# A change to a kernel

A Trainium2 kernel in raw Bass. Each change is traced through the code before it is run; then its result is given, and at the end why.

## The inputs

From the reference program:

~~~python
D_MODEL = 1024
BATCH = 1
SEQ = 128
DEPTH = 2
DEC_BATCH = 1
DEC_SEQ = 512
PAST_LEN = 128
GRID_W = 64
POOL_WINDOWS = (2, 4, 8, 16)
POOL_GROUPS = 4
POOL_GC = 128
POOL_WIDTH = POOL_GROUPS * POOL_GC
NA_HEADS = 8
NA_HEAD_DIM = 64
NA_WIDTH = NA_HEADS * NA_HEAD_DIM
NA_WIN_ROWS = 8
NA_WIN_COLS = 16
MLA_HEADS = 8
MLA_NOPE_DIM = 64
MLA_ROPE_DIM = 32
MLA_V_DIM = 64
MLA_QK_DIM = MLA_NOPE_DIM + MLA_ROPE_DIM
MLA_Q_LORA = 384
MLA_KV_LORA = 256
MLA_WIDTH = MLA_HEADS * MLA_V_DIM
N_BRANCHES = 3
BRANCH_WIDTH = 512
IN_SPLIT_SIZES = (POOL_WIDTH, NA_WIDTH, NA_WIDTH, NA_WIDTH, MLA_Q_LORA, MLA_KV_LORA, MLA_ROPE_DIM, N_BRANCHES * D_MODEL)
IN_COLS = POOL_WIDTH + 3 * NA_WIDTH + MLA_Q_LORA + MLA_KV_LORA + MLA_ROPE_DIM + N_BRANCHES * D_MODEL
N_GROUPS = 4
EXPERTS_PER_GROUP = 4
N_EXPERTS = N_GROUPS * EXPERTS_PER_GROUP
TOP_K = 2
EXPERT_FF = 256
ROPE_BASE = 10000.0
EPS = 1e-6
Q_BLOCK = 128
NEG_INF = -1e30
kernel_name = 'hybrid_diffusion_prefix_step'
~~~

The reference program's inputs, by name, type and shape:

~~~text
x_prompt: float32 [1, 128, 1024]
x_sample: float32 [1, 512, 1024]
cache_na_k: float32 [1, 2, 128, 8, 64]
cache_na_v: float32 [1, 2, 128, 8, 64]
cache_mla_ckv: float32 [1, 2, 128, 256]
cache_mla_kpe: float32 [1, 2, 128, 32]
c: float32 [1, 1024]
c_ctx: float32 [1024]
w_mod: float32 [2, 1024, 6144]
b_mod: float32 [2, 6144]
g_pre_mix: float32 [2, 1024]
g_post_mix: float32 [2, 1024]
g_pre_ffn: float32 [2, 1024]
g_post_ffn: float32 [2, 1024]
w_in: float32 [2, 1024, 5792]
w_pool: float32 [2, 4, 128, 128]
pool_scale: float32 [2, 512]
na_rpb: float32 [2, 8, 15, 31]
mla_q_norm: float32 [2, 384]
mla_w_uq: float32 [2, 384, 768]
mla_kv_norm: float32 [2, 256]
mla_w_ukv: float32 [2, 256, 1024]
w_branch: float32 [2, 3, 512, 1024]
w_out: float32 [2, 1024, 1024]
w_group_router: float32 [2, 1024, 4]
w_expert_router: float32 [2, 1024, 16]
w_exp_gate: float32 [2, 16, 1024, 256]
w_exp_up: float32 [2, 16, 1024, 256]
w_exp_down: float32 [2, 16, 256, 1024]
~~~

## The kernel

This version passes the check below. Parts that the changes do not touch are left out, as marked.

~~~python
import concourse.bass as bass
# ... lines 2 to 7 stand in the diff
AX_X = mybir.AxisListType.X
ds = bass.ds
P = 128
D = 1024
KD = D // P
N_CTX, N_LAT = 128, 512
T = N_CTX + N_LAT
TT = T // P
N_CACHE = 128
KEYS = T + N_CACHE
KT = KEYS // P
DEPTH = 2
GW = 64
ROWS = N_LAT // GW
WIN = 16
NH, HD = 8, 64
NM = NH * HD // P
RD = 32
QKD = HD + RD
QL, KVL = 384, 256
QT, KVT = QL // P, KVL // P
LOW = QL + KVL + RD
# ... lines 30 to 34 left out
FF = 256
# ... lines 36 to 39 left out
C_AT, L_AT = 8, 8 + N_CTX + 16
BLOCK = P
# ... lines 42 to 45 left out
U_AT, NQ_AT, NK_AT, NV_AT, LOW_AT, G_AT = 0, 512, 1024, 1536, 2048, 2048 + LOW
NPAIR = 3
NSLOT = 3
SLOT = 4096
LAG_PT, LAG_PV = 2, 3
def attention_steps():
    return [(h, t) for h in range(NH) for t in range(TT)]
# ... lines 53 to 56 left out
N_IN = 6
# ... lines 58 to 60 left out
        ("cnt", 0), ("mod", 10), ("mod", 11)]
def mod_before(n):
# ... lines 63 to 69 stand in the diff
        if t:
            jobs.append(("lowt", t - 1))
    jobs.append(("lowt", TT - 1))
    def attention(kind):
        units = attention_steps()
        for i in range(len(units) + LAG_PV):
# ... lines 76 to 79 left out
            if 0 <= i - LAG_PT < len(units):
                jobs.append((kind + "t", i - LAG_PT))
    attention("na")
    jobs += [("vm", t) for t in range(KT)] + [("kn", h) for h in range(NH)] + [("qm", h) for h in range(NH)]
    attention("ml")
    jobs += [("pool", g) for g in range(NM)]
# ... lines 86 to 100 stand in the diff
                     pool_scale, rpb_rows, q_norm, kv_norm, w_uq, w_ukv, w_branch, w_out, w_router,
                     w_gate, w_up, w_down, consts, zeros,
                     x_res, o_nk_t, o_nv, o_ckv_t, o_kpe):
    jobs, chunks = plan_jobs(), plan_chunks()
    PAIR_OF = {key: i % NPAIR for i, key in enumerate(jobs)}
    USE_OF = {key: i // NPAIR + 1 for i, key in enumerate(jobs)}
    SLOT_OF = {key: i % NSLOT for i, (key, _) in enumerate(chunks)}
    FILL_OF = {key: i // NSLOT + 1 for i, (key, _) in enumerate(chunks)}
    with ExitStack() as ctx:
        sems = []
        def sem(name):
            s = ctx.enter_context(nc.semaphore(name))
            sems.append(s)
# ... lines 114 to 130 stand in the diff
        router_sb = sb("router_sb", [P, KD * (NG + NE)])
        cols = sb("cols", [P, 2 * KD + NM + QT + KVT + 4])
        ids = sb("ids", [P, 64], U32)
        def view(buf, at, n, **kw):
            v = buf[:, at:at + n]
            if kw:
# ... lines 137 to 142 stand in the diff
        hb = view(pp, 0, 2 * D, a=2)
        h_t = view(hT, 0, KD * T, k=KD)
        nqT = view(r1, 0, NQ_W, m=NM)
        tb = view(r1, NQ_W, T_W, h=NH)
        nkT = view(r1, NQ_W + T_W, NK_W, m=NM)
        nv = view(r1, NQ_W + T_W + NK_W, NV_W, t=KT)
# ... lines 149 to 153 left out
        ckvT = view(low_t, QT * T, KVT * KEYS, k=KVT)
        ltm = view(low_tm, 0, 2 * LOW, a=2)
        probs = [view(pp, 0, T), view(pp, T, T), view(low_tm, 0, T)]
        probT = [view(pp, 2 * T, T), view(pp, 3 * T, T)]
        yT = [None, view(ysT, 0, NM * T, m=NM), view(ysT, NM * T, NM * T, m=NM)]
# ... lines 159 to 176 stand in the diff
        aux = [aux_na] * 4 + [aux_ml] * 2 + [view(low_tm, 0, 1024), view(low_t, 2 * D, 1024)] * 3
        modst = [st_in] * N_IN + [view(r1, tail, 512), view(pp, 2 * D, 512)] * 3
        w13 = [view(ring, (1 - s) * 6144, 4096) for s in range(2)]
        w2s = [view(ring, (1 - s) * 6144 + 4096, 2048) for s in range(2)]
        pro_w = [view(ring, i * SLOT, SLOT, k=KD) for i in range(3)] + [view(r1, 0, SLOT, k=KD)]
        pro_aux = view(r1, SLOT, 4 * 1024, a=4)
# ... lines 183 to 194 stand in the diff
            where[name] = (at, at + n)
            at += n
# ... lines 197 to 216 left out
        LG = NG + NE
# ... lines 218 to 235 left out
        src_id = [ids[:, 60:61], ids[:, 61:62]]
        src_ids = sb("src_ids", [P, NB], U32)[:, :]
# ... lines 238 to 243 stand in the diff
        h2_rows = nc.dram_tensor("h2_rows", [T, D], F32).ap()
        slot_token = nc.dram_tensor("slot_token", [NB * BLOCK, 1], U32).ap()
# ... lines 246 to 253 left out
        filled = [sem(f"filled{i}") for i in range(NPAIR)]
        freed = [sem(f"freed{i}") for i in range(NPAIR)]
        landed = [sem(f"landed{i}") for i in range(NSLOT)]
        aux_in = [sem(f"aux_in{i}") for i in range(2)]
        mod_row, bc_in, x_in = sem("mod_row"), sem("bc_in"), [sem(f"x_in{i}") for i in range(TT)]
        mod_stored = [sem(f"mod_stored{i}") for i in range(2)]
        bias_in, bias_masked, caches_in, small_in, kpe_in = (sem(n) for n in ("bias_in", "bias_masked", "caches_in", "small_in", "kpe_in"))
        pooled, pool_step, kpe_copied = (sem(n) for n in ("pooled", "pool_step", "kpe_copied"))
# ... lines 262 to 267 stand in the diff
        biased, exped, scaled, pv_done, o_freed = (sem(n) for n in ("biased", "exped", "scaled", "pv_done", "o_freed"))
        merged, x2_in, gb_in, bc2_in = sem("merged"), sem("x2_in"), sem("gb_in"), sem("bc2_in")
        x2_new, h2_ready, h2_stored = sem("x2_new"), sem("h2_ready"), sem("h2_stored")
        routed_a, routed_b, chosen, slots_ready, list_in, blocks_ready = (
            sem(n) for n in ("routed_a", "routed_b", "chosen", "slots_ready", "list_in", "blocks_ready"))
        scattered, id_ready, ran_on = sem("scattered"), sem("id_ready"), sem("ran_on")
        xg_in = [sem(f"xg_in{i}") for i in range(2)]
        picked = [sem(f"picked{i}") for i in range(TT)]
# ... lines 276 to 279 left out
        yo_stored = [sem(f"yo_stored{i}") for i in range(2)]
        mixed, x_stored, sq3, ms3, root3 = (sem(n) for n in ("mixed", "x_stored", "sq3", "ms3", "root3"))
        def pair_for(eng, key):
            if USE_OF[key] > 1:
                eng.wait_ge(freed[PAIR_OF[key]], USE_OF[key] - 1)
            return pair[PAIR_OF[key]]
        def await_job(eng, key):
            eng.wait_ge(filled[PAIR_OF[key]], USE_OF[key])
# ... lines 288 to 293 stand in the diff
        @block.sync
        def _(sp):
            sp.dma_start(cst[:, :], consts).then_inc(consts_in, 16)
            sp.dma_start(cvraw, c_t).then_inc(cv_in, 16)
            for i in range(4):
                sp.dma_start(pro_w[i], w_mod[0, :, i * 512:(i + 1) * 512].rearrange("(k p) n -> p k n", p=P)).then_inc(pro_in[i], 16)
            sp.dma_start(pro_aux[0:2], mod_aux[0, 0:4].rearrange("b r n -> r b n")).then_inc(pro_aux_in, 16)
            sp.dma_start(x_res, x0).then_inc(x_copied, 16)
            sp.wait_ge(pro_rows, 4)
            sp.dma_start(mod_rows[:, 0:4 * 512].rearrange("r (b n) -> r b n", b=4), pro_st[0:2]).then_inc(pro_stored, 16)
            with sp.Fori(0, DEPTH) as L:
                def src(key):
# ... lines 306 to 311 left out
                    if kind in ("u", "nq", "nk", "nv"):
                        c0 = {"u": U_AT, "nq": NQ_AT, "nk": NK_AT, "nv": NV_AT}[kind]
                        return wl[:, :, c0:c0 + 512]
                    if kind == "low":
                        c0 = LOW_AT + key[1] * (LOW // 2)
# ... lines 317 to 321 left out
                    if kind == "gate":
                        c0 = G_AT + key[2] * D + key[1] * 512
# ... lines 324 to 337 left out
                sp.wait_ge(pro_stored, 16)
                for g in range(2):
                    for i, c0 in enumerate((D, 0)):
                        sp.dma_start(bc1[g][:, i, :], mod_rows[g:g + 1, c0:c0 + D].partition_broadcast(P)).then_inc(bc_in, 16)
                sp.wait_ge(x_in[TT - 1], 16)
                h2_out = h2_rows.rearrange("(t p) d -> p t d", p=P)
# ... lines 344 to 350 stand in the diff
                        n = key[1]
# ... lines 352 to 363 stand in the diff
                    k, n = s.shape[1], s.shape[2]
                    dst = view(ring, SLOT_OF[key] * SLOT, k * n, k=k)
                    sp.dma_start(dst, s).then_inc(landed[SLOT_OF[key]], 16)
                for t in range(TT):
                    sp.wait_ge(h2_ready, t + 1)
                    sp.dma_start(h2_out[:, t, :], h2[:, t, :]).then_inc(h2_stored, 16)
                sp.wait_ge(scattered, 32 * TT)
# ... lines 371 to 397 left out
        def _(act):
# ... lines 399 to 401 left out
            with act.Fori(0, DEPTH) as L:
                def layer(t):
                    return t[ds(L, 1)]
                steps = [0]
                def chain(ins):
                    ins.then_inc(act_step, 1)
                    steps[0] += 1
                    act.wait_ge(act_step, steps[0])
                for t in range(TT):
                    act.dma_start(xt[:, t, :], x_res[t * P:(t + 1) * P, :]).then_inc(x_in[t], 16)
                act.dma_start(cols[:, 2 * KD:2 * KD + NM], layer(pool_scale).rearrange("a p n -> p (a n)")).then_inc(small_in, 16)
                act.dma_start(lown[:, 0:QT], layer(q_norm).rearrange("a p n -> p (a n)")).then_inc(small_in, 16)
# ... lines 414 to 419 stand in the diff
                                         ACT.Square, accum_out=ss[:, t:t + 1]).then_inc(sq_ready, 1)
                    act.wait_ge(ms_ready, t + 1)
                    nc.scalar.activation(rs[:, t:t + 1], rs[:, t:t + 1], ACT.Sqrt).then_inc(root_ready, 1)
# ... lines 423 to 448 stand in the diff
                                         accum_out=ss2[:, 2 * t:2 * t + 1])
                    nc.scalar.activation(pp[:, QL:QL + KVL], ps[:, LMID + QL:LMID + QL + KVL], ACT.Square,
                                         accum_out=ss2[:, 2 * t + 1:2 * t + 2]).then_inc(low_sq, 1)
                    if t >= 2:
                        await_job(act, ("lowt", t - 2))
# ... lines 454 to 463 left out
                units = attention_steps()
                def attention(kind, base):
                    for i in range(len(units) + LAG_PV):
# ... lines 467 to 473 left out
                        if i < len(units):
# ... lines 475 to 480 left out
                            else:
# ... lines 482 to 484 left out
                                nc.scalar.activation(probs[i % 3][:, 0:n], ps[:, MID:MID + n], ACT.Exp,
                                                     bias=negms[i % 3], scale=1.0 if kind == "na" else QKD ** -0.5,
                                                     accum_out=rsums[i % 3])\
                                    .then_inc(freed[PAIR_OF[(kind + "s", i)]], 1)
                attention("na", 0)
                act.wait_ge(caches_out, 48)
                for t in range(KT):
                    ps = await_job(act, ("vm", t))
                    nc.scalar.copy(vm[:, t, :], ps[:, 0:512]).then_inc(freed[PAIR_OF[("vm", t)]], 1)
                for h in range(NH):
# ... lines 495 to 506 stand in the diff
                    ps = await_job(act, ("gate", m, n))
                    if i >= 2:
# ... lines 509 to 515 stand in the diff
                def tail_transposed(t):
                    ps = await_job(act, ("ht", t))
                    if t >= 2:
                        await_job(act, ("lg", t - 2))
                    nc.scalar.copy(h2T[:, t % 2, :], ps[:, :]).then_inc(freed[PAIR_OF[("ht", t)]], 1)
# ... lines 521 to 523 left out
                for t in range(TT):
                    ps = await_job(act, ("y", t))
                    if t >= 2:
                        act.wait_ge(x2_new, t - 1)
                    nc.scalar.activation(yb[:, t % 2, :], ps[:, :], ACT.Square, accum_out=ss[:, t:t + 1]).then_inc(sq3, 1)
                    root(t, 2 * t + 1)
# ... lines 530 to 536 stand in the diff
                        tail_transposed(t - 1)
                tail_transposed(TT - 1)
# ... lines 539 to 542 left out
                await_mod_stored(act, N_IN)
# ... lines 544 to 576 left out
        def _(dve):
# ... lines 578 to 588 left out
            with dve.Fori(0, DEPTH) as L:
# ... lines 590 to 594 left out
                def mod_rows_of(n):
                    ps = await_job(dve, ("mod", n))
                    dve.wait_ge(aux_in[n % 2], 16 * (n // 2 + 1))
                    if mod_before(n) is not None:
                        await_mod_stored(dve, mod_before(n))
                    one = 1.0 if MODS[n][0] // 2 in (1, 4) else 0.0
                    V.scalar_tensor_tensor(out=modst[n][0:2], in0=ps[0:2, 0:512], scalar=one, in1=aux[n][0:2, 0:512],
# ... lines 602 to 607 stand in the diff
                    dve.wait_ge(root_ready, t + 1)
                    link(V.reciprocal(rstd[:, t:t + 1], rs[:, t:t + 1]))
# ... lines 610 to 613 left out
                    if t >= 2:
                        await_job(dve, ("xt", t - 2))
# ... lines 616 to 630 stand in the diff
                    tok = slice(t * P, (t + 1) * P)
                    V.tensor_tensor(cqT[:, :, tok], ps[:, 0:QL].rearrange("p (k c) -> p k c", k=QT),
                                    lown[:, 0:QT].unsqueeze(2).to_broadcast([P, QT, P]), ALU.mult)
                    V.tensor_tensor(ckvT[:, :, tok], ps[:, QL:QL + KVL].rearrange("p (k c) -> p k c", k=KVT),
                                    lown[:, QT:QT + KVT].unsqueeze(2).to_broadcast([P, KVT, P]), ALU.mult)
                    V.tensor_copy(kpeT[HD:QKD, tok], ps[HD:QKD, QL + KVL:QL + KVL + P])\
                        .then_inc(freed[PAIR_OF[("lowt", t)]], 1)
                dve.wait_ge(small_in, 80)
                for t in range(TT):
# ... lines 640 to 648 left out
                    last = V.tensor_scalar(tm[:, QL:QL + KVL], tm[:, QL:QL + KVL], rstd2[:, 2 * t + 1:2 * t + 2],
                                           None, ALU.mult)
                    if t:
# ... lines 652 to 658 left out
                        last = V.tensor_tensor(kp, kp, rot, ALU.add)
# ... lines 660 to 663 left out
                units = attention_steps()
# ... lines 665 to 714 left out
                for h in range(NH):
# ... lines 716 to 719 left out
                    V.tensor_tensor(qT[HD:QKD, h, N_CTX:T], ps[HD:QKD, lat], const("rope")[HD:QKD], ALU.mult)
                    V.tensor_tensor(swapped[HD:QKD], ps[QKD:P, lat], const("rope")[QKD:P], ALU.mult)\
                        .then_inc(freed[PAIR_OF[("qm", h)]], 1)
                    await_read(dve, ("qm", h))
                    V.tensor_tensor(qT[HD:QKD, h, N_CTX:T], qT[HD:QKD, h, N_CTX:T], swapped[HD:QKD], ALU.add)\
# ... lines 725 to 730 stand in the diff
                    out = mergedT[:, m, :] if n == 0 else prod[:, i % 2, :]
                    V.tensor_tensor(out, ps[:, MID:MID + T], sig[:, i % 2, :], ALU.mult)\
                        .then_inc(freed[PAIR_OF[("branch", m, n)]], 1)
                    if n:
                        await_read(dve, ("branch", m, n))
# ... lines 736 to 741 stand in the diff
                    dve.wait_ge(root3, count)
                    link(V.reciprocal(rstd[:, t:t + 1], rs[:, t:t + 1]))
                def logits(t):
                    ps = await_job(dve, ("lg", t))
                    V.tensor_copy(lg[:, t, :], ps[:, 0:LG]).then_inc(freed[PAIR_OF[("lg", t)]], 1)
                dve.wait_ge(gb_in, 32)
                dve.wait_ge(x2_in, 16)
# ... lines 749 to 819 left out
                for t in range(TT):
                    last = V.scalar_tensor_tensor(out=slots[:, t, :], in0=blk_start, scalar=float(BLOCK),
# ... lines 822 to 880 left out
        def _(pool):
            G = nc.gpsimd
            G.memset(src_ids, 0).then_inc(ids_zeroed, 1)
            pool.wait_ge(ids_zeroed, 1)
# ... lines 885 to 891 stand in the diff
                pool.dma_start(full[b], zeros).then_inc(rows_zeroed, 16)
            pool.wait_ge(consts_in, 16)
            with pool.Fori(0, DEPTH) as L:
                steps = [0]
                def link(ins):
# ... lines 897 to 908 stand in the diff
                    link(G.tensor_tensor(sum_a[:, 1:PADT], u[:, 0:PADT - 1], u[:, 1:PADT], ALU.add))
                    cur, nxt, lo, hi = sum_a, sum_b, 1, PADT
                    for d in (1, 2, 4)[:g]:
                        link(G.tensor_tensor(nxt[:, lo + d:hi - d], cur[:, lo:hi - 2 * d], cur[:, lo + 2 * d:hi], ALU.add))
                        cur, nxt, lo, hi = nxt, cur, lo + d, hi - d
                    link(G.tensor_scalar(nxt[:, C_AT:L_AT + N_LAT], cur[:, C_AT:L_AT + N_LAT], 1.0 / w, None, ALU.mult))
                    for i, (a, b) in enumerate(((C_AT, L_AT), (C_AT + N_CTX - 8, L_AT + N_LAT - 8))):
                        for c in (a, b):
                            ins = G.tensor_tensor(nxt[:, c:c + 8], nxt[:, c:c + 8], edge[:, g, i, :], ALU.mult)
                    link(ins)
                    G.tensor_tensor(u[:, C_AT:L_AT + N_LAT], nxt[:, C_AT:L_AT + N_LAT], u[:, C_AT:L_AT + N_LAT],
                                    ALU.subtract).then_inc(pooled, 1)
                    pool.wait_ge(pooled, g + 1)
                await_job(pool, ("vm", 0))
                await_read(pool, ("lowt", TT - 1))
# ... lines 924 to 929 stand in the diff
                                            tok_ids[:, i % TT:i % TT + 1], None).then_inc(scattered, 16)
                pool.wait_ge(list_in, 16)
# ... lines 932 to 959 left out
        def _(pe):
            pe.wait_ge(cv_ready, 1)
            pe.wait_ge(consts_in, 16)
            for i in range(4):
                pe.wait_ge(pro_in[i], 16)
                for k in range(KD):
                    last = nc.tensor.matmul(pair[i // 2][0:2, (i % 2) * 512:(i % 2 + 1) * 512], cvec[:, k, :],
# ... lines 967 to 969 left out
            with pe.Fori(0, DEPTH) as L:
                def chunk(key, k, n):
                    pe.wait_ge(landed[SLOT_OF[key]], 16 * FILL_OF[key])
                    return view(ring, SLOT_OF[key] * SLOT, k * n, k=k)
                def mm(out, lhsT, rhs, first, last):
                    return nc.tensor.matmul(out, lhsT, rhs, start=first, stop=last, skip_group_check=True)
                def channels(key, w, c0, kt, rhs, width, at_, rows=P):
                    ps = pair_for(pe, key)
                    half = width // 2
                    for j in range(2):
                        for k in range(kt):
# ... lines 981 to 986 stand in the diff
                        for k in range(kt):
                            last = mm(ps[:, a:a + n], lhs[:, k, t * P:(t + 1) * P], w[:, k, :], k == 0, k == kt - 1)
                    last.then_inc(filled[PAIR_OF[key]], 1)
                def turned(key, pieces):
                    ps = pair_for(pe, key)
                    for s, a in pieces:
                        last = nc.tensor.transpose(ps[0:s.shape[1], a:a + P], s, ident)
                    last.then_inc(filled[PAIR_OF[key]], 1)
                def modulate(n):
                    w = chunk(("mod", n), KD, 512)
                    ps = pair_for(pe, ("mod", n))
                    for k in range(KD):
                        last = mm(ps[0:2, 0:512], cvec[:, k, :], w[:, k, :], k == 0, k == KD - 1)
                    last.then_inc(filled[PAIR_OF[("mod", n)]], 1)
# ... lines 1001 to 1019 stand in the diff
                    tm = ltm[:, t % 2, :]
                    pieces = [(tm[:, k * P:(k + 1) * P], k * P) for k in range(QT + KVT)]
                    pieces.append((tm[:, QL + KVL - HD:LOW], QL + KVL))
                    turned(("lowt", t), pieces)
# ... lines 1024 to 1028 left out
                units = attention_steps()
                def attention(kind, base):
                    n_pairs = NM * (kind == "ml")
                    def scores(i):
# ... lines 1033 to 1039 left out
                        if t == 0:
                            last = mm(ps[:, MID:MID + P], q, k[:, 0:P], True, True)
                        else:
                            for j in range(2):
                                last = mm(ps[:, MID + j * (T // 2):MID + (j + 1) * (T // 2)], q,
                                          k[:, P + j * (T // 2):P + (j + 1) * (T // 2)], True, True)
                        last.then_inc(filled[PAIR_OF[(kind + "s", i)]], 1)
                    def transposes(i):
# ... lines 1048 to 1050 left out
                        for j in range(n):
                            last = nc.tensor.transpose(ps[:, j * P:(j + 1) * P], probs[i % 3][:, j * P:(j + 1) * P], ident)
                        last.then_inc(filled[PAIR_OF[(kind + "t", i)]], 1)
                    def values(i):
# ... lines 1055 to 1061 left out
                        for j, kt in enumerate(keys):
                            last = mm(opair[p0:p0 + HD, t * P:(t + 1) * P], v[:, kt, h * HD:(h + 1) * HD],
# ... lines 1064 to 1092 left out
                for g in range(NM):
                    ps = pair_for(pe, ("pool", g))
                    wg = wpool_sb[:, g * P:(g + 1) * P]
                    mm(ps[:, 1024 - T:512], wg, u_pad[:, g, C_AT:C_AT + N_CTX], True, True)
                    mm(ps[:, 512:1024], wg, u_pad[:, g, L_AT:L_AT + N_LAT], True, True)\
# ... lines 1098 to 1106 stand in the diff
                        pe.wait_ge(o_freed, 2 * NM)
                    channels(("branch", m, n), wb, (m % 4) * P, NM, yT[n], T, MID)
                pe.wait_ge(merged, KD)
                wa, wb = chunk(("out", 0), KD, 512), chunk(("out", 1), KD, 512)
# ... lines 1111 to 1115 left out
                def tail_logits(t):
                    await_read(pe, ("ht", t))
                    ps = pair_for(pe, ("lg", t))
                    for k in range(KD):
                        last = mm(ps[:, 0:LG], h2T[:, t % 2, k * P:(k + 1) * P], router_sb[:, k * LG:(k + 1) * LG],
# ... lines 1121 to 1140 left out
                def gathered(b, s, rnd):
                    pe.wait_ge(xg_in[s], rnd * 16 + 16)
                    pe.wait_ge(t_freed, b + 1)
                    for k in range(KD):
                        last = nc.tensor.transpose(pair[0][:, k * P:(k + 1) * P], xg[:, s, k * P:(k + 1) * P], ident)
                    last.then_inc(t_filled, 1)
                def up(b, s, rnd):
# ... lines 1148 to 1150 left out
                    for j in range(2 * FT):
                        w = w13[s][:, (j // FT) * 2048:(j // FT + 1) * 2048].rearrange("p (k f) -> p k f", k=KD)
                        for k in range(KD):
                            last = mm(pair[1][:, s * 512 + j * P:s * 512 + (j + 1) * P],
# ... lines 1155 to 1157 left out
                def down(b, s, rnd):
# ... lines 1159 to 1162 left out
                    for j in range(2):
                        for k in range(FT):
                            last = mm(out[:, j * 512:(j + 1) * 512], hid[:, s, k * P:(k + 1) * P],
# ... lines 1166 to 1222 left out
    c0 = np.clip(np.arange(GW) - WIN // 2, 0, GW - WIN)
# ... lines 1224 to 1263 left out
~~~

## The check

Each version is built for the chip and then run in the instruction-level simulator with its race detector on. The run must end, and the outputs must be finite and agree with the reference within bounds. A version can fail by a data race, a semaphore race, a deadlock, NaN or inf, wrong values, a read of memory that it has not written, or a refusal by the build. The simulator fills memory that was never written with NaN and refuses most reads of bytes that still belong to an earlier tile.

## Change 1, to the kernel above

~~~diff
--- before.py
+++ after.py
@@ -2,6 +2,7 @@
 from concourse import mybir
 from contextlib import ExitStack
 F32 = mybir.dt.float32
+F32R = mybir.dt.float32r
 U32 = mybir.dt.uint32
 ALU = mybir.AluOpType
 ACT = mybir.ActivationFunctionType
@@ -63,7 +64,7 @@
     return n - 1 if n < N_IN else n - 2 if n >= N_IN + 2 else None
 def plan_jobs():
     jobs = [("xt", t) for t in range(TT)]
-    jobs += [("nk", m) for m in range(NM)] + [("nv", t) for t in range(TT)]
+    jobs += [("nk", m) for m in range(NM)] + [("nv", a, t) for a in range(2) for t in range(TT)]
     jobs += [("nq", m) for m in range(NM)] + [("u", m) for m in range(NM)]
     for t in range(TT):
         jobs.append(("low", t))
@@ -86,15 +87,20 @@
     for m, n in MERGE:
         jobs += [("gate", m, n), ("branch", m, n)]
     return jobs + TAIL
+HALVES = [(("nk",), a, ("nk", 2 * a + 1)) for a in range(2)] + [(("nv",), a, ("nv", a, TT - 1)) for a in range(2)]
+HALVES += [((kind,), a, (kind, 2 * a + 1)) for kind in ("nq", "u") for a in range(2)]
+N_WIN = len(HALVES)
+HALVES += [(("gate", c, n), a, ("gate", 4 * c + 2 * a + 1, n)) for c in range(2) for n in range(3) for a in range(2)]
+HALF_OF = {(key, a): i for i, (key, a, _) in enumerate(HALVES)}
 def plan_chunks():
     def mods(a, b):
         return [(("mod", n), ("mod", n)) for n in range(a, b)]
-    chunks = [(("nk",), ("nk", NM - 1)), (("nv",), ("nv", TT - 1)), (("nq",), ("nq", NM - 1)), (("u",), ("u", NM - 1))]
+    chunks = [((kind,), None) for kind in ("nk", "nv", "nq", "u")]
     chunks += [(("low", 0), ("low", TT - 1)), (("low", 1), ("low", TT - 1))]
     chunks += mods(0, 4) + [(("ukv",), ("kn", NH - 1)), (("uq",), ("qm", NH - 1))] + mods(4, N_IN)
     for c in range(2):
         for n in range(3):
-            chunks += [(("gate", c, n), ("gate", 4 * c + 3, n)), (("branch", c, n), ("branch", 4 * c + 3, n))]
+            chunks += [(("gate", c, n), None), (("branch", c, n), ("branch", 4 * c + 3, n))]
     chunks += [(("out", 0), ("y", TT - 1)), (("out", 1), ("y", TT - 1))] + mods(N_IN, NMOD)
     return chunks
 def bass_hybrid_step(nc, x0, k_cache_t, v_cache, ckv_cache_t, kpe_cache_t, c_t, mod_aux, w_mod, w_in, w_pool,
@@ -114,17 +120,21 @@
             return s
         def sb(name, shape, dt=F32):
             return ctx.enter_context(nc.sbuf_tensor(name, shape, dt))
+        def twins(name, n):
+            with nc.sbuf_tensor(name + "_r", [P, n], F32R) as as_r:
+                pass
+            return sb(name, [P, n]), as_r
         ring = sb("ring", [P, NSLOT * SLOT])
         hT = sb("hT", [P, KD * T])
-        ysT = sb("ysT", [P, 2 * NM * T])
+        ysT, ysT_r = twins("ysT", 2 * NM * T)
         NQ_W, T_W, NK_W, NV_W = NM * T, NH * DR * GW, NM * KEYS, KT * 512
         R1_W = NQ_W + T_W + NK_W + NV_W
-        r1 = sb("r1", [P, R1_W])
-        pp = sb("pp", [P, 4 * T])
-        low_t = sb("low_t", [P, QT * T + KVT * KEYS])
-        low_tm = sb("low_tm", [P, 2 * LOW])
+        r1, r1_r = twins("r1", R1_W)
+        PART = KD * 256
+        mid, mid_r = twins("mid", 4 * PART)
+        LOW_W = QT * T + KVT * KEYS
+        assert LOW_W + KEYS + 2 * LOW + 4 * T <= 4 * PART
         u_sb = sb("u_sb", [P, NM * PADT])
-        kpeT = sb("kpeT", [P, KEYS])
         cst = sb("cst", [P, consts.shape[1]])
         small = sb("small", [P, 1000])
         wpool_sb = sb("wpool_sb", [P, NM * P])
@@ -137,6 +147,14 @@
                 (name, size), = kw.items()
                 v = v.rearrange(f"p ({name} z) -> p {name} z", **{name: size})
             return v
+        low_t = view(mid, 0, LOW_W)
+        kpeT = view(mid, LOW_W, KEYS)
+        low_tm = view(mid, LOW_W + KEYS, 2 * LOW)
+        pp = view(mid, LOW_W + KEYS + 2 * LOW, 4 * T)
+        w_high = [view(mid_r, 2 * i * PART, PART, k=KD) for i in range(2)]
+        w_low = [view(mid_r, (2 * i + 1) * PART, PART, k=KD) for i in range(2)]
+        h_high, h_low = view(ysT_r, 0, TT * D, t=TT), view(r1_r, NQ_W, TT * D, t=TT)
+        g_high, g_low = view(r1_r, 0, KD * T, k=KD), view(r1_r, KD * T, KD * T, k=KD)
         xt = view(ysT, 0, TT * D, t=TT)
         bc1 = [view(u_sb, 0, 2 * D, a=2),
                view(r1, NQ_W + T_W + NK_W, 2 * D, a=2)]
@@ -159,18 +177,18 @@
         u_pad = view(u_sb, 0, NM * PADT, m=NM)
         sum_a = view(ysT, NM * T, PADT)
         sum_b = view(ysT, NM * T + PADT, PADT)
-        mergedT = view(r1, 0, KD * T, k=KD)
-        yT[0] = view(r1, KD * T, NM * T, m=NM)
-        sig = view(r1, (KD + NM) * T, 2 * T, a=2)
-        prod = view(r1, (KD + NM + 2) * T, 2 * T, a=2)
-        x2 = view(r1, (KD + NM + 4) * T, TT * D, t=TT)
-        assert (KD + NM + 4) * T + TT * D <= R1_W
+        mergedT = view(hT, 0, KD * T, k=KD)
+        yT[0] = view(r1, 2 * KD * T, NM * T, m=NM)
+        sig = view(r1, (2 * KD + NM) * T, 2 * T, a=2)
+        prod = view(r1, (2 * KD + NM + 2) * T, 2 * T, a=2)
+        x2 = view(r1, KD * T, TT * D, t=TT)
         gb1 = view(u_sb, 0, 2 * D, a=2)
-        bc2 = view(hT, 0, 4 * D, a=4)
+        bc2 = view(r1, 0, 4 * D, a=4)
         yb = view(pp, 0, 2 * D, a=2)
         h2 = view(ysT, 0, TT * D, t=TT)
         h2T = view(low_t, 0, 2 * D, a=2)
-        tail = (KD + NM + 4) * T + TT * D
+        squares = view(r1, 4 * D, D)
+        tail = (2 * KD + NM + 4) * T
         assert NH * T + NH * KEYS + KT * 512 + 1024 <= R1_W and tail + 512 <= R1_W
         aux_na, aux_ml = view(ysT, NM * T + 2 * PADT, 1024), view(r1, R1_W - 1024, 1024)
         st_in = view(low_tm, T, 512)
@@ -183,12 +201,12 @@
         pro_st = view(r1, 2 * SLOT, 4 * 512, a=4)
         xg = view(r1, 0, 2 * D, a=2)
         xgT = view(r1, 2 * D, 2 * D, a=2)
-        yo = view(r1, 4 * D, 2 * D, a=2)
-        sil = view(r1, 6 * D, 2 * FF, a=2)
-        hid = view(r1, 6 * D + 2 * FF, 2 * FF, a=2)
+        yo = view(r1, 10 * D, 2 * D, a=2)
+        sil = view(r1, 12 * D, 2 * FF, a=2)
+        hid = view(r1, 12 * D + 2 * FF, 2 * FF, a=2)
         gb2 = view(u_sb, 0, 2 * D, a=2)
-        picks = [view(ysT, 2 * t * D, 2 * D, a=2) if t < 2 else view(r1, 2 * (t - 2) * D, 2 * D, a=2) for t in range(TT)]
-        assert 6 * D + 4 * FF <= (KD + NM + 4) * T
+        picks = [view(ysT, 2 * t * D, 2 * D, a=2) if t < 2 else view(r1, (0, 2, 10)[t - 2] * D, 2 * D, a=2) for t in range(TT)]
+        assert 10 * D >= 2 * KD * T and 12 * D + 4 * FF <= R1_W
         at = 0
         where = {}
         for name, n in CONST_COLS:
@@ -238,6 +256,7 @@
         pair = [ctx.enter_context(nc.psum_tensor(f"pair{i}", [P, 1024], F32)) for i in range(NPAIR)]
         opair = ctx.enter_context(nc.psum_tensor("opair", [P, 1024], F32))
         MID = 512 - T // 2
+        TMID = 512 - 2 * P
         KMID = 512 - KEYS // 2
         LMID = 512 - LOW // 2
         mod_rows = nc.dram_tensor("mod_rows", [2, MOD], F32).ap()
@@ -262,6 +281,8 @@
         dve_step, act_step = sem("dve_step"), sem("act_step")
         ms_ready, root_ready = sem("ms_ready"), sem("root_ready")
         sq_ready, h_ready = sem("sq_ready"), sem("h_ready")
+        high_ready, parts_ready, h_high_ready, h_parts_ready, g_high_ready, g_parts_ready = (
+            sem(n) for n in ("high_ready", "parts_ready", "h_high_ready", "h_parts_ready", "g_high_ready", "g_parts_ready"))
         low_sq, low_ms, low_root, low_scaled = sem("low_sq"), sem("low_ms"), sem("low_root"), sem("low_scaled")
         caches_out, kpe_out = sem("caches_out"), sem("kpe_out")
         q_ready = sem("q_ready")
@@ -288,6 +309,10 @@
             return pair[PAIR_OF[key]]
         def await_read(eng, key):
             eng.wait_ge(freed[PAIR_OF[key]], USE_OF[key])
+        def half_source(eng, i):
+            key, a, _ = HALVES[i]
+            eng.wait_ge(landed[SLOT_OF[key]], 16 * FILL_OF[key])
+            return view(ring, SLOT_OF[key] * SLOT, SLOT, k=KD)[:, :, a * 256:(a + 1) * 256]
         def await_mod_stored(eng, n):
             eng.wait_ge(mod_stored[n % 2], 16 * (n // 2 + 1))
         block = ctx.enter_context(nc.Block())
@@ -344,7 +369,10 @@
                 for i, (key, _) in enumerate(chunks):
                     if i >= NSLOT:
                         before, last_reader = chunks[i - NSLOT]
-                        await_job(sp, last_reader)
+                        if last_reader is None:
+                            sp.wait_ge(parts_ready, HALF_OF[(before, 1)] + 1)
+                        else:
+                            await_job(sp, last_reader)
                         if before[0] == "mod":
                             store_mods(before[1])
                     if key[0] == "mod":
@@ -352,12 +380,14 @@
                         j, ahead = MODS[n]
                         if mod_before(n) is not None:
                             store_mods(mod_before(n))
+                        if n == 0:
+                            await_job(sp, ("u", NM - 1))
                         if n == 4:
                             sp.wait_ge(o_freed, NM)
                         if n == N_IN:
                             store_mods(n - 1)
                             await_mod_stored(sp, n - 1)
-                            await_job(sp, ("pool", NM - 1))
+                            await_job(sp, ("gate", KD - 1, 2))
                         sp.dma_start(aux[n][0:2], mod_aux[ds((L + ahead) % DEPTH, 1)][:, j:j + 1].rearrange("a b r n -> (a b r) n"))\
                             .then_inc(aux_in[n % 2], 16)
                     s = src(key)
@@ -414,6 +444,11 @@
                 act.dma_start(lown[:, QT:QT + KVT], layer(kv_norm).rearrange("a p n -> p (a n)")).then_inc(small_in, 16)
                 act.dma_start(view(wpool_sb, 0, NM * P, g=NM), layer(w_pool).rearrange("a g c d -> c (a g) d")).then_inc(small_in, 16)
                 act.dma_start(view(router_sb, 0, KD * LG, k=KD), layer(w_router).rearrange("a (k p) n -> p (a k) n", p=P)).then_inc(small_in, 16)
+                def split_high(i):
+                    if i >= 2:
+                        await_job(act, HALVES[i - 2][2])
+                    w = half_source(act, i)
+                    nc.scalar.copy(w_high[i % 2], w).then_inc(high_ready, 1)
                 for t in range(TT):
                     act.wait_ge(x_in[t], 16)
                     nc.scalar.activation(hT[:, t * D:(t + 1) * D], xt[:, t, :],
@@ -423,26 +458,37 @@
                 act.wait_ge(pro_stored, 16)
                 act.dma_start(nkT[:, :, T:KEYS], layer(k_cache_t).rearrange("a (m p) t -> p (a m) t", p=P)).then_inc(caches_in, 16)
                 act.dma_start(nv[:, KT - 1, :], layer(v_cache).rearrange("a p n -> p (a n)")).then_inc(caches_in, 16)
+                for t in range(TT):
+                    ps = await_job(act, ("xt", t))
+                    nc.scalar.copy(h_high[:, t, :], ps[:, :]).then_inc(h_high_ready, 1)
+                    nc.scalar.copy(h_t[:, :, t * P:(t + 1) * P], ps[:, :].rearrange("p (k c) -> p k c", k=KD))\
+                        .then_inc(freed[PAIR_OF[("xt", t)]], 1)
+                    if t == 2:
+                        split_high(0)
+                split_high(1)
+                for m in range(NM):
+                    ps = await_job(act, ("nk", m))
+                    nc.scalar.copy(nkT[:, m, 0:T], ps[:, TMID:TMID + T]).then_inc(freed[PAIR_OF[("nk", m)]], 1)
+                    if m % 2:
+                        split_high(2 + m // 2)
+                await_read(act, ("nk", NM - 1))
+                act.dma_start(layer(o_nk_t).rearrange("a (m p) t -> p (a m) t", p=P), nkT[:, :, 0:N_CTX]).then_inc(caches_out, 16)
+                split_high(4)
+                split_high(5)
+                await_read(act, ("nv", 1, 0))
+                act.dma_start(layer(o_nv).rearrange("a p n -> p (a n)"), nv[:, 0, :]).then_inc(caches_out, 16)
+                for m in range(NM):
+                    ps = await_job(act, ("nq", m))
+                    nc.scalar.mul(nqT[:, m, :], ps[:, TMID:TMID + T], HD ** -0.5).then_inc(freed[PAIR_OF[("nq", m)]], 1)
+                    if m % 2:
+                        split_high(6 + m // 2)
+                await_job(act, ("u", NM - 1))
                 act.dma_start(ckvT[:, :, T:KEYS], layer(ckv_cache_t).rearrange("a (k p) t -> p (a k) t", p=P)).then_inc(caches_in, 16)
                 act.dma_start(kpeT[HD:QKD, T:KEYS], layer(kpe_cache_t).rearrange("a p t -> p (a t)")).then_inc(caches_in, 16)
                 tr = layer(rpb_rows).rearrange("a q h r c -> q (a h) r c")
                 tb4 = tb.rearrange("p h (r c) -> p h r c", c=GW)
                 act.dma_start(tb4[0:GW], tr[:, :, 1:1 + DR, :]).then_inc(bias_in, 16)
                 act.dma_start(tb4[GW:P], tr[:, :, 0:DR, :]).then_inc(bias_in, 16)
-                for t in range(TT):
-                    ps = await_job(act, ("xt", t))
-                    nc.scalar.copy(h_t[:, :, t * P:(t + 1) * P], ps[:, :].rearrange("p (k c) -> p k c", k=KD))\
-                        .then_inc(freed[PAIR_OF[("xt", t)]], 1)
-                for m in range(NM):
-                    ps = await_job(act, ("nk", m))
-                    nc.scalar.copy(nkT[:, m, 0:T], ps[:, MID:MID + T]).then_inc(freed[PAIR_OF[("nk", m)]], 1)
-                await_read(act, ("nk", NM - 1))
-                act.dma_start(layer(o_nk_t).rearrange("a (m p) t -> p (a m) t", p=P), nkT[:, :, 0:N_CTX]).then_inc(caches_out, 16)
-                await_read(act, ("nv", 0))
-                act.dma_start(layer(o_nv).rearrange("a p n -> p (a n)"), nv[:, 0, :]).then_inc(caches_out, 16)
-                for m in range(NM):
-                    ps = await_job(act, ("nq", m))
-                    nc.scalar.mul(nqT[:, m, :], ps[:, MID:MID + T], HD ** -0.5).then_inc(freed[PAIR_OF[("nq", m)]], 1)
                 for t in range(TT):
                     ps = await_job(act, ("low", t))
                     nc.scalar.activation(pp[:, 0:QL], ps[:, LMID:LMID + QL], ACT.Square,
@@ -495,12 +541,14 @@
                     ps = await_job(act, ("kn", h))
                     nc.scalar.copy(kT[0:HD, h, :], ps[0:HD, KMID:KMID + KEYS]).then_inc(freed[PAIR_OF[("kn", h)]], 1)
                 attention("ml", len(units))
+                split_high(N_WIN)
+                act.wait_ge(pv_done, 2 * len(units))
+                split_high(N_WIN + 1)
                 for g in range(NM):
                     ps = await_job(act, ("pool", g))
                     nc.scalar.mul(yT[0][:, g, :], ps[:, 1024 - T:1024], psc[:, g:g + 1]).then_inc(freed[PAIR_OF[("pool", g)]], 1)
                 for n in (N_IN - 2, N_IN - 1):
                     await_mod_stored(act, n)
-                act.dma_start(x2, x_res.rearrange("(t p) d -> p t d", p=P)).then_inc(x2_in, 16)
                 for g in range(2):
                     act.dma_start(gb1[:, g, :], mod_rows[g:g + 1, 2 * D:3 * D].partition_broadcast(P)).then_inc(gb_in, 16)
                 for i, (m, n) in enumerate(MERGE):
@@ -509,7 +557,10 @@
                         await_read(act, ("branch", *MERGE[i - 2]))
                     nc.scalar.activation(sig[:, i % 2, :], ps[:, MID:MID + T], ACT.Sigmoid)\
                         .then_inc(freed[PAIR_OF[("gate", m, n)]], 1)
+                    if i % 2 and N_WIN + 2 + i // 2 < len(HALVES):
+                        split_high(N_WIN + 2 + i // 2)
                 await_job(act, ("gate", KD - 1, 2))
+                act.dma_start(x2, x_res.rearrange("(t p) d -> p t d", p=P)).then_inc(x2_in, 16)
                 for g in range(2):
                     act.dma_start(bc2[:, 2 * g, :], mod_rows[g:g + 1, 4 * D:5 * D].partition_broadcast(P)).then_inc(bc2_in, 16)
                     act.dma_start(bc2[:, 2 * g + 1, :], mod_rows[g:g + 1, 3 * D:4 * D].partition_broadcast(P)).then_inc(bc2_in, 16)
@@ -530,7 +581,7 @@
                     act.wait_ge(x2_new, t + 1)
                     if t >= 1:
                         act.wait_ge(sq3, 2 * t)
-                    nc.scalar.activation(hT[:, 4 * D:5 * D], x2[:, t, :], ACT.Square,
+                    nc.scalar.activation(squares, x2[:, t, :], ACT.Square,
                                          accum_out=ss[:, t:t + 1]).then_inc(sq3, 1)
                     root(t, 2 * t + 2)
                     if t:
@@ -602,6 +653,10 @@
                                            op0=ALU.add, op1=ALU.add).then_inc(freed[PAIR_OF[("mod", n)]], 1)
                     await_read(dve, ("mod", n))
                     V.tensor_tensor(modst[n][0:2], modst[n][0:2], aux[n][0:2, 512:1024], ALU.mult).then_inc(mod_row, 1)
+                def split_low(i):
+                    dve.wait_ge(high_ready, i + 1)
+                    w = half_source(dve, i)
+                    V.tensor_tensor(w_low[i % 2], w, w_high[i % 2], ALU.subtract).then_inc(parts_ready, 1)
                 for t in range(TT):
                     dve.wait_ge(sq_ready, t + 1)
                     V.tensor_scalar(rs[:, t:t + 1], ss[:, t:t + 1], 1.0 / D, EPS, ALU.mult, ALU.add).then_inc(ms_ready, 1)
@@ -616,15 +671,21 @@
                     link(V.scalar_tensor_tensor(out=hb[:, t % 2, :], in0=xt[:, t, :], scalar=rstd[:, t:t + 1],
                                                 in1=rows[:, 0, :], op0=ALU.mult, op1=ALU.mult))
                     V.tensor_tensor(hb[:, t % 2, :], hb[:, t % 2, :], rows[:, 1, :], ALU.add).then_inc(h_ready, 1)
-                for t in range(TT):
-                    ps = await_job(dve, ("nv", t))
-                    V.tensor_copy(nv[:, t, :], ps[:, 0:512]).then_inc(freed[PAIR_OF[("nv", t)]], 1)
+                for i in range(4):
+                    split_low(i)
+                for a in range(2):
+                    for t in range(TT):
+                        ps = await_job(dve, ("nv", a, t))
+                        V.tensor_copy(nv[:, t, a * 256:(a + 1) * 256], ps[:, 0:256]).then_inc(freed[PAIR_OF[("nv", a, t)]], 1)
+                    split_low(4 + a)
+                for i in range(6, N_WIN):
+                    split_low(i)
                 for a, b in ((0, C_AT), (C_AT + N_CTX, L_AT), (L_AT + N_LAT, PADT)):
                     V.memset(u_pad[:, :, a:b], 0.0)
                 for m in range(NM):
                     ps = await_job(dve, ("u", m))
-                    V.tensor_copy(u_pad[:, m, C_AT:C_AT + N_CTX], ps[:, MID:MID + N_CTX])
-                    V.tensor_copy(u_pad[:, m, L_AT:L_AT + N_LAT], ps[:, MID + N_CTX:MID + T])\
+                    V.tensor_copy(u_pad[:, m, C_AT:C_AT + N_CTX], ps[:, TMID:TMID + N_CTX])
+                    V.tensor_copy(u_pad[:, m, L_AT:L_AT + N_LAT], ps[:, TMID + N_CTX:TMID + T])\
                         .then_inc(freed[PAIR_OF[("u", m)]], 1)
                 def low_transposed(t):
                     ps = await_job(dve, ("lowt", t))
@@ -725,6 +786,9 @@
                         .then_inc(q_ready, 1)
                     dve.wait_ge(q_ready, h + 1)
                 attention("ml", len(units))
+                for i in range(N_WIN, N_WIN + 2):
+                    split_low(i)
+                dve.wait_ge(g_parts_ready, KD)
                 for i, (m, n) in enumerate(MERGE):
                     ps = await_job(dve, ("branch", m, n))
                     await_read(dve, ("gate", m, n))
@@ -736,6 +800,8 @@
                         ins = V.tensor_tensor(mergedT[:, m, :], mergedT[:, m, :], prod[:, i % 2, :], ALU.add)
                         if n == 2:
                             ins.then_inc(merged, 1)
+                    if i % 2 and N_WIN + 2 + i // 2 < len(HALVES):
+                        split_low(N_WIN + 2 + i // 2)
                 def inverse_root(t, count):
                     dve.wait_ge(sq3, count)
                     V.tensor_scalar(rs[:, t:t + 1], ss[:, t:t + 1], 1.0 / D, EPS, ALU.mult, ALU.add).then_inc(ms3, 1)
@@ -885,7 +951,7 @@
             with nc.allow_non_contiguous_dma(reason="four-byte rows"):
                 pool.dma_start(slot_token.rearrange("(b p) o -> p (b o)", p=P), src_ids).then_inc(list_zeroed, 16)
             pool.wait_ge(list_zeroed, 16)
-            await_job(pool, ("nk", 0))
+            await_job(pool, ("xt", 0))
             full = expert_out.rearrange("(b p) d -> b p d", p=P)
             least = 2 * T // BLOCK
             for b in range(least, NB):
@@ -897,12 +963,17 @@
                     ins.then_inc(pool_step, 1)
                     steps[0] += 1
                     pool.wait_ge(pool_step, steps[0])
+                for t in range(TT):
+                    pool.wait_ge(h_high_ready, t + 1)
+                    await_read(pool, ("xt", t))
+                    G.tensor_tensor(h_low[:, t, :].rearrange("p (k c) -> p k c", k=KD), h_t[:, :, t * P:(t + 1) * P],
+                                    h_high[:, t, :].rearrange("p (k c) -> p k c", k=KD), ALU.subtract)\
+                        .then_inc(h_parts_ready, 1)
                 pool.wait_ge(bias_in, 32)
                 tbr = r1[:, NQ_W:NQ_W + T_W].rearrange("p (r c) -> p r c", c=GW)
                 G.tensor_tensor(tbr, tbr, const("mask").unsqueeze(1).to_broadcast([P, NH * DR, GW]), ALU.add)\
                     .then_inc(bias_masked, 1)
                 await_read(pool, ("u", NM - 1))
-                await_job(pool, ("xt", TT - 1))
                 edge = const("edge").rearrange("p (g a b) -> p g a b", g=NM, a=2)
                 for g, w in enumerate(POOL_W):
                     u = u_pad[:, g, :]
@@ -924,6 +995,12 @@
                 pool.wait_ge(caches_in, 64)
                 for h in range(NH):
                     G.tensor_copy(kT[HD:QKD, h, :], kpeT[HD:QKD, :]).then_inc(kpe_copied, 1)
+                await_job(pool, ("mls", len(attention_steps()) - 1))
+                for k in range(KD):
+                    G.tensor_copy(g_high[:, k, :], h_t[:, k, :]).then_inc(g_high_ready, 1)
+                for k in range(KD):
+                    pool.wait_ge(g_high_ready, k + 1)
+                    G.tensor_tensor(g_low[:, k, :], h_t[:, k, :], g_high[:, k, :], ALU.subtract).then_inc(g_parts_ready, 1)
                 pool.wait_ge(slots_ready, 1)
                 for i in range(2 * TT):
                     pool.indirect_dma_start(slot_token, bass.IndirectOffsetOnAxis(ap=slot_ids[:, i:i + 1], axis=0),
@@ -981,6 +1058,22 @@
                             last = mm(ps[0:rows, at_ + j * half:at_ + (j + 1) * half], w[:, k, c0:c0 + rows],
                                       rhs[:, k, j * half:(j + 1) * half], k == 0, k == kt - 1)
                     last.then_inc(filled[PAIR_OF[key]], 1)
+                def three_products(out, w_parts, x_parts, first, last):
+                    for j, (a, b) in enumerate(((0, 0), (0, 1), (1, 0))):
+                        ins = mm(out, w_parts[a], x_parts[b], first and j == 0, last and j == 2)
+                    return ins
+                by_tile = [(TMID + 128 * a, 128 * (b - a), lambda k, a=a, b=b: [x[:, a:b, k * P:(k + 1) * P] for x in (h_high, h_low)])
+                           for a, b in ((0, 2), (2, TT))]
+                by_channel = [(MID + a, T // 2, lambda k, a=a: [x[:, k, a:a + T // 2] for x in (g_high, g_low)])
+                              for a in (0, T // 2)]
+                def channels_split(key, i, c0, pieces):
+                    pe.wait_ge(parts_ready, i + 1)
+                    ps = pair_for(pe, key)
+                    for a, n, parts_at in pieces:
+                        for k in range(KD):
+                            w = [x[i % 2][:, k, c0:c0 + P] for x in (w_high, w_low)]
+                            last = three_products(ps[:, a:a + n], w, parts_at(k), k == 0, k == KD - 1)
+                    last.then_inc(filled[PAIR_OF[key]], 1)
                 def tokens(key, parts, kt, lhs, t):
                     ps = pair_for(pe, key)
                     for w, a, n in parts:
@@ -1001,19 +1094,22 @@
                 for t in range(TT):
                     pe.wait_ge(h_ready, t + 1)
                     turned(("xt", t), [(hb[:, t % 2, k * P:(k + 1) * P], k * P) for k in range(KD)])
+                pe.wait_ge(h_parts_ready, TT)
+                for m in range(NM):
+                    channels_split(("nk", m), m // 2, m % 2 * P, by_tile)
+                for a in range(2):
+                    pe.wait_ge(parts_ready, 3 + a)
+                    for t in range(TT):
+                        ps = pair_for(pe, ("nv", a, t))
+                        for k in range(KD):
+                            last = three_products(ps[:, 0:256], [x[:, t, k * P:(k + 1) * P] for x in (h_high, h_low)],
+                                                  [x[a][:, k, :] for x in (w_high, w_low)], k == 0, k == KD - 1)
+                        last.then_inc(filled[PAIR_OF[("nv", a, t)]], 1)
+                for m in range(NM):
+                    channels_split(("nq", m), 4 + m // 2, m % 2 * P, by_tile)
+                for m in range(NM):
+                    channels_split(("u", m), 6 + m // 2, m % 2 * P, by_tile)
                 await_read(pe, ("xt", TT - 1))
-                w = chunk(("nk",), KD, 512)
-                for m in range(NM):
-                    channels(("nk", m), w, m * P, KD, h_t, T, MID)
-                w = chunk(("nv",), KD, 512)
-                for t in range(TT):
-                    tokens(("nv", t), [(w, 0, 512)], KD, h_t, t)
-                w = chunk(("nq",), KD, 512)
-                for m in range(NM):
-                    channels(("nq", m), w, m * P, KD, h_t, T, MID)
-                w = chunk(("u",), KD, 512)
-                for m in range(NM):
-                    channels(("u", m), w, m * P, KD, h_t, T, MID)
                 wa, wb = chunk(("low", 0), KD, LOW // 2), chunk(("low", 1), KD, LOW // 2)
                 def low_transposes(t):
                     pe.wait_ge(low_scaled, t + 1)
@@ -1098,9 +1194,10 @@
                         .then_inc(filled[PAIR_OF[("pool", g)]], 1)
                 for m, n in MERGE:
                     if m % 4 == 0:
-                        wg = chunk(("gate", m // 4, n), KD, 512)
                         wb = chunk(("branch", m // 4, n), NM, 512)
-                    channels(("gate", m, n), wg, (m % 4) * P, KD, h_t, T, MID)
+                    if n == 0 and m == 0:
+                        pe.wait_ge(g_parts_ready, KD)
+                    channels_split(("gate", m, n), HALF_OF[(("gate", m // 4, n), m % 4 // 2)], m % 2 * P, by_channel)
                     if n == 0 and m == 0:
                         await_read(pe, ("pool", NM - 1))
                     if n == 2 and m == 0:
~~~

### Trace

1. Hunks, in order.
- F32R is added, and `nv` jobs are split by half `a`. `HALVES` has 8 window halves and 12 gate halves. The `nk nv nq u gate` chunks lose their PE last reader.
- `twins` gives ysT, r1 and mid an F32R alias. `low_t`, `kpeT`, `low_tm` and `pp` become views of `mid`, beside `w_high`, `w_low`, `h_high`, `h_low`, `g_high`, `g_low`.
- mergedT, yT[0], sig, prod, x2, bc2, squares, yo, sil, hid and picks move. TMID and six semaphores are new.
- SP: ring reuse waits on `parts_ready`; aux loads get new guards.
- ACT: `split_high`, h_high copies, cache and bias loads moved later, x2 load later.
- DVE: `split_low`, half-width nv, a wait on `g_parts_ready`.
- Pool: h_low, g_high, g_low; the zeroing wait moves to ("xt", 0).
- PE: three-product matmuls.

2. Layout of `mid`, in fp32 columns. LOW_W = 3*640 + 2*768 = 3456.
- low_t 0..3456, kpeT 3456..4224, low_tm 4224..5568, pp 5568..8128, end 8192.
- PART = 2048: w_high[0] 0..2048, w_low[0] 2048..4096, w_high[1] 4096..6144, w_low[1] 6144..8192.
- The four removed tensors summed to 8128 columns, so growth is 256 bytes per partition.

3. Does w_high[1] or w_low[1] hit hb (pp 0..2048 = 5568..7616) while PE transposes it? `split_high(1)` follows `await_job(act, ("xt", t))` for t = 4, and `split_low(1)` waits `high_ready` 2. Closed. `split_high(0)` at t = 2 writes 0..2048, clear of hb.

4. h_high[t] lies on xt[t]. ACT writes it after job xt t, which follows `h_ready` t+1, hence DVE's last read. ACT's squares were answered through `ms_ready`. h_low is r1 2560..7680. The old assert needs R1_W = 8704 + T_W >= 15360, so T_W >= 6656 and h_low stays inside tb. The tb loads now follow `await_job(act, ("u", NM - 1))`, after PE's last read of h_low. The prologue's pro_aux and pro_w[3] are finished before `pro_stored`, which ACT waits for. Closed.

5. Window halves by hand. Half 0 goes to slot 0 and half 1 to slot 1. At nk m = 1 ACT runs `split_high(2)`, which waits ("nk", 1). At m = 3, half 3 waits ("nk", 3). Half 4 waits ("nv", 0, 4), and DVE drains those jobs after `split_low(3)`. DVE then waits for `high_ready` 5 in `split_low(4)`, which ACT supplies. Half 5 waits ("nv", 1, 4); PE needs only `parts_ready` 4 for it. Halves 6 and 7 follow nq 1 and nq 3. No cycle. Ring slot 0 is refilled with u at `parts_ready` 2, after both halves of nk are read by ACT and DVE.

6. PSUM. `by_tile` gives 256..512 and 512..896: one bank each, 256 and 384 columns. `by_channel` gives 192..512 and 512..832. Only the first of 24 products per piece has start set, and each piece owns its bank while it runs. The Trainium skill's bank rule is kept. The consumers of nk, nq and u read from TMID, 640 columns, and nv reads 0:256.

7. o_nv reads nv[:, 0, :] after `await_read(act, ("nv", 1, 0))`. DVE wrote half 0 earlier in its FIFO, so both halves are in. kpeT and ckvT cache loads follow the last u job. aux[0] at ysT 3904..4928 overlaps h_high, and `if n == 0: await_job(sp, ("u", NM - 1))` covers it.

8. Gate inputs. Pool waits `("mls", 39)`, so PE is past every ML score. By the assert's order, qT is 0..5120, kT 5120..11264 and vm 11264..14336; the defining lines are left out. g_high 0..5120 and g_low 5120..10240 then miss vm. mergedT overwrites h_t only after DVE's wait `g_parts_ready` 8. yT[0] at 10240..12800 touches vm, but ACT has waited `pv_done` 80. x2 loads after ("gate", 7, 2). These close.

9. Gate halves 8 and 9. Half 8: w_high[0] lies on cqT/ckvT, whose matmul readers vm, kn and qm are before ML attention; w_low[0] also covers most of kpeT, copied by Pool before the scores. Half 9: w_high[1] = 4096..6144 covers the end of kpeT, low_tm and the first part of pp. What lives there? `probs[2]` is 4224..4864 and probs[0] starts at 5568; both are covered by `act.wait_ge(pv_done, 2 * len(units))`.
A third tenant is `st_in = view(low_tm, T, 512)`, at 4224 + 640 = 4864..5376. It is `modst[n]` for n = 0..5, the row that `store_mods` sends to mod_rows by DMA.

10. Is the store of mod 5 finished before `split_high(9)`? The chunk indices are nk 0, nv 1, nq 2, u 3, low 4 and 5, mod0..3 6..9, ukv 10, uq 11, mod4 12, mod5 13, gate(0,0) 14, branch 15, gate(0,1) 16.
- At index 13, `store_mods(mod_before(5))` stores mod 4. DVE awaits that store before writing row 5.
- `store_mods(5)` runs only at index 16, where `before` is mod5. Chunk gate(0,0) was issued two indices earlier, so its `landed` value says nothing of that store.
- `split_high(9)` waits for job ("u", 3), `landed` of gate(0,0), and before it `pv_done` 80. None is an increment of mod_stored[1].
- ACT's `for n in (N_IN - 2, N_IN - 1): await_mod_stored(act, n)` stands after `split_high(N_WIN + 1)` and after the four pool copies.
- DVE meets the store of mod 5 only with later mods, and SP waits for it at n == N_IN, after the gates.
So ACT writes 4096..6144 while nothing printed orders the DMA's read of 4864..5376. Before the change, low_tm was not rewritten here; that wait served the mod_rows reads that follow it.

11. Could another chain cover it? PE and DVE take part in mod 5 but neither waits for its store in the printed text. By the Trainium skill's page on DMA, only the full completion increment shows that a DMA has finished. The middle lines of ACT's attention are left out; a wait on mod_stored there would close this. None was required by the old layout, since st_in misses probs[2] by starting at T. In time, the store is probably issued well before the last PV, so the bytes may be right, but the order is missing.

12. Remaining places. From i = 1 on, half 10 waits ("gate", 1, 0), just awaited, and gate(0,1) lands after mod 5. For i = 5, gate(0,2) needs branch(3,0), which PE reaches earlier, so no deadlock appears. Mods 6 and up load aux after ("gate", 7, 2), clear of the parts. xg at r1 0..2048 lies on bc2, whose reads end before h2 is stored; the gather's wait is left out. `yo` 10240..12288, `sil` and `hid` to 13312 lie on finished yT[0] and sig. picks[4] overlaps yo as it did at 4D.

13. Weighing. Slots, banks, ring reuse and the new counters close. One access stays open: ACT's copy into w_high[1] for half 9 against the store of modulation row 5 from st_in. It is a missing order on every schedule, though the values would most likely be right. A happens-before detector is forecast to report it as a data race; the doubt left is the unseen ACT attention lines.

Verdict before the run: it fails with a data race (chance of passing: 33 in 100).

### Result

The version failed with a data race.

~~~text
RaceCondition: Single-core race (core 0)
WRITE(mid_r) without proper synchronization with prior op READ(mid) that updates mod_stored1 to 48, but this WRITE only waited on mod_stored1 >= 32. The prior op is SDMA packets on HWDGE queue of SP (qSPDynamicHW) engines 0,1 (#40 on engine 0).
Prior Instruction I-214 :  SP DMACopy wait:S[mod_row]>=6 out=[dt.float32@mod_rows_set+4608:[[6144, 2], [1, 512]]] in=[dt.float32@mid_set+4864:[[8192, 2], [1, 512]]] queue=qSPDynamicHW mode=Copy oob_is_err=True cce_op=AluOpType.bypass single_packet=False ant_dge_precooked=True  update:S[mod_stored1]+=16
Current Instruction I-1218 : ACT TensorCopy wait:S[landed2]>=80 out=[dt.float32r@mid_r_set+4096:[[8192, 128], [1, 2048]]] in=[dt.float32@ring_set+8448:[[12288, 128], [512, 8], [1, 256]]]  update:S[high_ready]++1
~~~

## Trying a fix

Step 10 found this: I-214 stores row 5 from `mid` 4864, raising mod_stored1 to 48, while I-1218, half 9's copy at `mid_r` 4096, is covered only to 32. ACT's existing wait for rows 4 and 5 must precede `split_high(N_WIN + 1)`.

~~~diff
--- before.py
+++ after.py
@@ -544,10 +544,10 @@
                 split_high(N_WIN)
                 act.wait_ge(pv_done, 2 * len(units))
+                for n in (N_IN - 2, N_IN - 1):
+                    await_mod_stored(act, n)
                 split_high(N_WIN + 1)
                 for g in range(NM):
                     ps = await_job(act, ("pool", g))
                     nc.scalar.mul(yT[0][:, g, :], ps[:, 1024 - T:1024], psc[:, g:g + 1]).then_inc(freed[PAIR_OF[("pool", g)]], 1)
-                for n in (N_IN - 2, N_IN - 1):
-                    await_mod_stored(act, n)
                 for g in range(2):
                     act.dma_start(gb1[:, g, :], mod_rows[g:g + 1, 2 * D:3 * D].partition_broadcast(P)).then_inc(gb_in, 16)
~~~

ACT now waits for mod_stored1 at 48 before half 9, so the store has finished reading. SP reaches the row 5 store at chunk 16 after qm 7 and the mod jobs, and needs `parts_ready` 10 only at chunk 17, so no cycle arises. The `gb1` reads keep their wait. The main doubt is a hidden second race, such as the left-out `kpe_out` store against `w_high[1]` over `low_tm`. Chance of passing: 77 in 100.

The patched version passed the check.

The run confirms that waiting for both row stores before half 9 removes the reported race and that no second fault follows. The patched version was not run on a chip. The patch cures the fault: the same waits stand earlier, and the change is kept whole. It gives up the chance for half 9's copy and the pool copies to run ahead of those stores. The forecast's doubt about the `kpe_out` store rests on left-out lines; this run reported nothing there.

## Why change 1 failed

The deciding rule is that an engine may overwrite bytes which a DMA reads only once it is ordered after the end of that read, as by a wait for that DMA's full completion increment. It comes from the message, and the Trainium skill's page on DMA supports it for completion.

Before the change `low_tm` was a buffer of its own and no weight part lay on it, so ACT's later wait only had to serve the `mod_rows` reads behind it.

On a chip the order is missing too. A late store would send weight parts to `mod_rows`. A store already finished would do no damage, and how often it is late is not run.

The trace in hindsight. The trace's forecast of a data race was right. Step 10 decided it, with step 9 naming the tenant. Step 1's list is wrong if it is read as placing every name in `mid`: of the new parts only `w_high` and `w_low` lie there, while `h_high` is in `ysT_r` and `h_low`, `g_high` and `g_low` are in `r1_r`, as steps 4 and 8 use them. Step 8's layout of `qT`, `kT` and `vm` rests on left-out lines, as it says; step 7's 3904 needs `PADT`, and step 12's loop positions need `MERGE`, both left out. Step 11's doubt about an unseen wait in ACT's attention is settled: only 32 had been waited for. That the store is issued well before the last PV stays a guess, not run. The trace named no second fault, and the patched version showed none.

To carry over. When separate buffers are merged and a new tenant is laid over a staging area that a DMA reads, check that an engine's first write of the new tenant is ordered after that DMA's full count, by a wait on that engine or through another engine that has waited, and that the wait does not merely stand somewhere later on the same engine.
